# A change to a kernel

A Trainium2 kernel in raw Bass. Each change is traced through the code before it is run; then its result is given, and at the end why.

## The inputs

From the reference program:

~~~python
D_MODEL = 1024
BATCH = 1
SEQ = 512
DEPTH = 2
N_MIXERS = 2
EPS = 1e-6
NEG_INF = -1e30
HG_HEADS = 8
HG_DK = 128
HG_DV = D_MODEL // HG_HEADS
HG_CHUNK = 64
NSA_HEADS = 16
NSA_KV = 4
NSA_GROUP = NSA_HEADS // NSA_KV
NSA_HD = D_MODEL // NSA_HEADS
CMP_LEN = 32
CMP_STRIDE = 16
SEL_LEN = 64
SEL_TOPK = 16
WINDOW = 512
Q_BLOCK = 32
FORCED_SCORE = 1e4
D_FF = 2816
CONV_W = 3
DEPTH_2 = 1
D_MIX = D_MODEL
ATT_WIDTH = D_MIX // 2
POOL_WIDTH = D_MIX - ATT_WIDTH
HEAD_DIM = 64
N_HEADS = ATT_WIDTH // HEAD_DIM
IDX_HEADS = 4
IDX_DIM = 64
IDX_ROPE_DIM = 32
INDEX_TOPK = 256
POOL_WINDOWS = (2, 4, 8, 16)
N_POOL_GROUPS = len(POOL_WINDOWS)
POOL_CH = POOL_WIDTH // N_POOL_GROUPS
ROPE_THETA = 10000.0
NORM_EPS = 1e-6
Q_BLOCK_2 = 128
IN_SPLITS = (ATT_WIDTH, ATT_WIDTH, ATT_WIDTH, IDX_HEADS * IDX_DIM, IDX_DIM, IDX_HEADS, POOL_WIDTH)
IN_COLS = sum(IN_SPLITS)
_drawn_inputs = setup_inputs
def setup_inputs(seed=0):
    out = dict(first_inputs(seed))
    for name, value in second_inputs(seed + 1).items():
        if name != "x":
            out[name + "_2"] = value
    return out
def setup_inputs(seed=0):
    import zlib
    import numpy as np
    out = dict(_drawn_inputs(seed))
    spreads = {}
    factors = {'norm_mix': 4.153,
     'norm_ffn': 4.608,
     'hg_gnorm': 6.855,
     'nsa_cmp_pe': 4.018,
     'ffn_conv_b': 6.146,
     'ffn1_norm_2': 4.722,
     'mix_norm_2': 4.058,
     'q_norm_2': 8.0,
     'k_norm_2': 8.0,
     'ffn2_norm_2': 7.487,
     'pool_scale_2': 2.713}
    for name, (base, spread) in spreads.items():
        noise = np.random.default_rng([zlib.crc32(name.encode()), seed]).standard_normal(out[name].shape)
        drawn = base * np.exp(spread * noise) if base else spread * noise
        out[name] = __import__('jax').numpy.asarray(drawn.astype(out[name].dtype))
    for name, factor in factors.items():
        out[name] = (out[name] * factor).astype(out[name].dtype)
    return out
~~~

## The kernel

This version passes the check below. Parts that the changes do not touch are left out, as marked.

~~~python
import numpy as np
import concourse.bass as bass
import concourse.mybir as mybir
F32 = mybir.dt.float32
F32R = mybir.dt.float32r
I32 = mybir.dt.int32
ALU = mybir.AluOpType
ACT = mybir.ActivationFunctionType
AX = mybir.AxisListType
P = 128
S = 512
D = 1024
# ... lines 13 to 22 left out
def constants():
# ... lines 24 to 30 left out
    put("ones", np.ones((P, P)))
# ... lines 32 to 93 left out
class Kernel:
# ... lines 95 to 115 left out
    def memory(self):
        nc, sb = self.nc, self.sb
        self.free = (nc.sbuf_base + 31) // 32 * 32
        self.const = sb("const", [P, self.const_at["ones"][0] + P])
# ... lines 120 to 131 left out
        self.ps = nc.alloc_psum_tensor("ps", [P, 8, S], F32)
        self.eps, self.lb, self.oml = self.small[:, 0:1], self.small[:, 8:16], self.small[:, 16:24]
        self.first = [self.m_raw[0][:, :], self.m_raw[1][:, :]] + [self.m_acc[:, k, :] for k in (2, 3, 4)]
        self.ident, self.ones = (self.const[:, o:o + w] for o, w in (self.const_at[n] for n in ("ident", "ones")))
# ... lines 136 to 244 left out
    def plan(self):
        io, units, self.unit = self.io, [], {}
        self.vec_at, self.vec_rows = self.vectors()
        self.v = {n: self.vecs[:, t, o:o + k] for n, (t, o, k, _) in self.vec_at.items()}
        self.mod_b = self.v["ada_b"].rearrange("p (l a k) -> p l a k", l=2, a=6)
        def group(tag, pieces, width=512):
            self.unit[tag] = len(units)
            for u in range(4):
                units.append((pieces(u), width))
        def k_tiles(w, cols):
            return lambda u: [(kk, slice(0, cols.stop - cols.start), w[(2 * u + kk) * P:(2 * u + kk + 1) * P, cols])
                              for kk in range(2)]
        def both(gate_w, up_w, f0):
            cols = slice(f0 * P, f0 * P + 256)
            return lambda u: [(slice(0, 2), slice(half * 256, half * 256 + 256),
                               w[2 * u * P:(2 * u + 2) * P, cols].rearrange("(kk p) c -> p kk c", p=P))
                              for half, w in enumerate((gate_w, up_w))]
        def ffn(tag, gate_w, up_w, down_w):
            for g in range(UP_GROUPS):
                group((tag, g), both(gate_w, up_w, 2 * g))
            self.unit[tag, "down"] = len(units)
            for half in DOWN_HALVES:
                for pair in range(UP_GROUPS):
                    units.append(([(kk, slice(0, 512), down_w[(2 * pair + kk) * P:(2 * pair + kk + 1) * P, half * 512:half * 512 + 512])
                                   for kk in range(2)], 512))
        w = io["hg_w_in"][0]
        for n, base in (("f", D), ("q", 0), ("v", 2 * D), ("g", 3 * D)):
            for gi in range(2):
                group(("hg", n, gi), k_tiles(w, slice(base + gi * 512, base + gi * 512 + 512)))
        for gi in range(2):
            group(("hg_out", gi), k_tiles(io["hg_w_out"][0], slice(gi * 512, gi * 512 + 512)))
        ffn("ffn_a", io["ffn_w_up"][0][:, 0:FF], io["ffn_w_up"][0][:, FF:2 * FF], io["ffn_w_down"][0])
        w = io["nsa_w_in"][0]
        def strided(off):
            return lambda u: [(kk, slice(0, 512), w[(2 * u + kk) * P:(2 * u + kk + 1) * P, 1536:2560]
                               .rearrange("p (b c) -> p b c", b=2)[:, :, off:off + 256]) for kk in range(2)]
        for gi, pieces in enumerate((k_tiles(w, slice(1024, 1536)), k_tiles(w, slice(0, 512)), k_tiles(w, slice(512, 1024)),
                                     strided(0), strided(256), k_tiles(w, slice(2560, 2608)))):
            group(("nsa", gi), pieces, 48 if gi == 5 else 512)
        for gi in range(2):
            group(("nsa_out", gi), k_tiles(io["nsa_w_out"][0], slice(gi * 512, gi * 512 + 512)))
        ffn("ffn_b", io["ffn_w_up"][1][:, 0:FF], io["ffn_w_up"][1][:, FF:2 * FF], io["ffn_w_down"][1])
        ffn("ffn_c", io["ffn1_w_gate_2"][0], io["ffn1_w_up_2"][0], io["ffn1_w_down_2"][0])
        w = io["w_in_2"][0]
        for gi, (c0, width) in enumerate(((1536, 324), (0, 512), (512, 512), (1024, 512), (1860, 512))):
            group(("dsa", gi), k_tiles(w, slice(c0, c0 + width)), width)
        for gi in range(2):
            group(("dsa_out", gi), k_tiles(io["w_out_2"][0], slice(gi * 512, gi * 512 + 512)))
        ffn("ffn_d", io["ffn2_w_gate_2"][0], io["ffn2_w_up_2"][0], io["ffn2_w_down_2"][0])
        self.units = units
    def half(self, t, width):
        return t[:, :].rearrange("p (a b) -> p a b", a=2)[:, :, 0:width]
MOD_BESIDE = [(0, 2, 0), (0, 3, 1), (0, 4, 2), (0, 5, 3), (1, 5, 0), (1, 0, 0), (1, 1, 1), (1, 2, 2), (1, 3, 3), (1, 4, 4)]
POOL_SQUARES = ("hg", "ffn_a", "nsa", "ffn_b", "ffn_c", "dsa")
DOWN_HALVES = (1, 0)
def norm_order(tag):
    return [4, 5, 6, 7, 0, 1, 2, 3] if tag.startswith("ffn") else list(range(KD))
def norm_bank(tag):
    return 4 if tag.startswith("ffn") else 0
def sync_program(K):
    nc, sp = K.nc, K.sp
    for u in range(2 * KD):
        if u >= FIRST:
            sp.wait_ge(*K["mod_ready"].at(("first", u - FIRST)))
        nc.sync.dma_start(K.first[u % FIRST], K.io["ada_w"][0, u % KD * P:(u % KD + 1) * P, u // KD * D:(u // KD + 1) * D]) \
            .then_inc(*K.first_landed[u % FIRST].up(u, 16))
    for u, (pieces, width) in enumerate(K.units):
        if u >= RAW:
            sp.wait_ge(*K["w_low"].at(u - RAW))
        two = K.w_raw[u % RAW][:, :].rearrange("p (kk c) -> p kk c", kk=2)
        for kk, cols, src in pieces:
            nc.sync.dma_start(two[:, kk, cols], src).then_inc(*K.raw_landed[u % RAW].more(u))
    out = K.io["out"].rearrange("b (t p) d -> p (b t) d", p=P)
    for half in DOWN_HALVES:
        for t in range(TT):
            cols = slice(half * 512, half * 512 + 512)
            sp.wait_ge(*K["out_copied"].at((t, half)))
            nc.sync.dma_start(out[:, t:t + 1, cols], K.out_tok[:, t:t + 1, cols]).then_inc(*K.out_stored.more("all"))
    sp.wait_ge(*K.out_stored.at("all"))
def tensor_program(K):
    tensor_start(K)
    tensor_hgrn_in(K)
    tensor_hgrn_mix(K)
# ... lines 328 to 333 stand in the diff
    tensor_norm_rest(K, "ffn_a", 6)
# ... lines 335 to 356 stand in the diff
    for tile, n in enumerate(K.vec_rows):
        nc.tensor.transpose(K.ps[:, 4 + tile, 0:n], K.rows[0:n, tile, :], K.ident[0:n, 0:n]) \
            .then_inc(*K["vec_turned"].up(tile))
    for kt in range(KD):
        if kt >= 4:
            pe.wait_ge(*K["x_in"].at(kt - 4))
        for t in range(TT):
            ins = nc.tensor.transpose(K.ps[:, kt % 4, t * P:(t + 1) * P], K.xin[:, t, kt * P:(kt + 1) * P], K.ident)
        ins.then_inc(*K["x_turned"].up(kt))
    pe.wait_ge(*K["x_in"].at(KD - 1))
    tensor_norm_rest(K, "first", 0)
# ... lines 368 to 373 stand in the diff
                                 K.ones[:, 0:1], start=True, stop=True)
    ins.then_inc(*K["mod_summed"].up(K["mod_summed"].n))
def tensor_mod_sum(K, layer, part, bank):
    slot = next(s for l, a, s in MOD_BESIDE if (l, a) == (layer, part))
    K.pe.wait_ge(*K["mod_unit_added"].at((layer, part, KD - 1)))
    if part == 5:
        K.pe.wait_ge(*K["rstd"].at(("hg", "ln")))
    else:
        K.pe.wait_ge(*K["x_new"].at(("ffn_a", 7)))
    tensor_mod_columns(K, slot, bank, 0)
def tensor_square_sum(K, tag, kt):
    sq, order = (K.scratch["ffn_b"] if tag == "final" else K.scratch[tag])[0], norm_order(tag)
    src, start = sq[kt % 2], kt == order[0]
    if tag in POOL_SQUARES and kt == order[3]:
        K.pe.wait_ge(*K["squares_added"].at((tag, 3)))
        src, start = K.sq_sum[tag], True
    else:
        K.pe.wait_ge(*K["squared"].at((tag, kt)))
    K.nc.tensor.matmul(K.ps[:, norm_bank(tag), :], K.ones, src[:, :], start=start, stop=kt == order[-1]) \
        .then_inc(*K["x_squares_summed"].up((tag, kt)))
def tensor_norm_rest(K, tag, first):
    for kt in norm_order(tag)[first:]:
        tensor_square_sum(K, tag, kt)
def tensor_unit_products(K, tag, u, items, done=None):
    n = 0
    for at, (out, lhsT, rhs, start, stop) in enumerate(items):
        ins = K.nc.tensor.matmul(out, lhsT, rhs, start=start, stop=stop)
        last = at == len(items) - 1
        if last:
            ins.then_inc(*K["unit_multiplied"].up(u))
        elif stop and done:
            ins.then_inc(*K["feature_sum"].up((tag, n)))
        if stop and done:
            done(n)
            n += 1
    if done:
        assert n
def feature_items(K, u, banks, moving=None, count=KD, by_bank=False):
    items = []
    hi, lo = K.w_hi[u[0] % SPL], K.w_lo[u[0] % SPL]
    m_hi, m_lo = moving or (K.h_hi, K.h_lo)
    order = [(kk, n) for kk in range(2) for n in range(4)]
    for kk, n in sorted(order, key=lambda o: o[1]) if by_bank else order:
        kt, c, out = 2 * u[1] + kk, kk * 512 + n * P, K.ps[:, banks[n], :]
        items += [(out, hi[:, c:c + P], m_hi[:, kt, :], kt == 0, False), (out, hi[:, c:c + P], m_lo[:, kt, :], False, False),
                  (out, lo[:, c:c + P], m_hi[:, kt, :], False, kt == count - 1)]
    return items
def token_items(K, u, banks, width):
    items = []
    hi, lo = K.w_hi[u[0] % SPL], K.w_lo[u[0] % SPL]
    for kk in range(2):
        kt = 2 * u[1] + kk
        w = slice(kk * 512, kk * 512 + width)
        for t, b in enumerate(banks):
            out, tok = K.ps[:, b, 0:width], slice(t * P, (t + 1) * P)
            items += [(out, K.h_hi[:, kt, tok], hi[:, w], kt == 0, False), (out, K.h_lo[:, kt, tok], hi[:, w], False, False),
                      (out, K.h_hi[:, kt, tok], lo[:, w], False, kt == KD - 1)]
    return items
def tensor_group(K, h_tag, u0, banks, width=None, beside=None):
    for u in range(4):
        K.pe.wait_ge(*K["h_low"].at((h_tag, 2 * u + 1)))
        K.pe.wait_ge(*K["w_low"].at(u0 + u))
        at = (u0 + u, u)
        tensor_unit_products(K, None, u0 + u, feature_items(K, at, banks) if width is None else token_items(K, at, banks, width))
        if beside:
            beside(u)
def tensor_hgrn_in(K):
    pe = K.pe
    for i, n in enumerate("fqvg"):
        for gi in range(2):
            for b in range(4 * gi, 4 * gi + 4):
                if i:
                    evac_wait(K, pe, ("hg", "fqvg"[i - 1], b))
                elif gi:
                    pe.wait_ge(*K["vec_copied"].at(3))
                    pe.wait_ge(*K["mod_ready"].at("mod01"))
            if i == 0 and gi == 0:
                pe.wait_ge(*K["rstd"].at(("first", "ln")))
            tensor_group(K, "hg_in", K.unit["hg", n, gi], range(4 * gi, 4 * gi + 4))
def evac_wait(K, e, key):
    _, n, b = key
    by_act = n in "fg" or b % 2 == 0
    e.wait_ge(*(K["act_evac"] if by_act else K["dve_evac"]).at(key))
def tensor_hgrn_mix(K):
# ... lines 458 to 461 left out
    def scores(h, m):
# ... lines 463 to 467 left out
        for c in range(TT):
            gc = K.hg_g[r][:, c * P:(c + 1) * P]
            ins = nc.tensor.matmul(K.ps[:, r, c * P:(c + 1) * P], gc, gc if m < 7 else K.ones, start=True, stop=True)
        ins.then_inc(*K["hg_scores"].up(n))
    def turn(h):
        for src, ready, bank, what in ((K.hg_vs, "hg_value_copy", 3, "v"), (K.hg_kd, "hg_key", 4, "k")):
# ... lines 474 to 476 left out
            for c in range(TT):
                w = slice(c * P, (c + 1) * P)
                ins = nc.tensor.transpose(K.ps[:, bank, w], src[:, w], K.ident)
# ... lines 480 to 504 left out
        for after, fn in ((4, turn), (9, carry), (13, output)):
            if (n - after) % 8 == 0 and 0 <= (n - after) // 8 < KD:
                fn((n - after) // 8)
    for kt in range(KD):
        pe.wait_ge(*K["squared"].at(("head", kt)))
        nc.tensor.matmul(K.ps[:, kt, :], K.ones, K.hg_diff[kt % 2][:, :], start=True, stop=True).then_inc(*K["head_sum"].up(kt))
# ... lines 511 to 575 left out
    before = {"ffn_a": "hg", "ffn_b": "nsa", "ffn_c": "final", "ffn_d": "dsa"}[tag]
# ... lines 577 to 584 left out
def tensor_nsa_in(K):
# ... lines 586 to 588 left out
    def bias():
        pe.wait_ge(*K["c_prep"].at(("part", 1)))
        pe.wait_ge(*K["dve_evac"].at(("nsa", 4, 0)))
        for kv in range(2):
            ins = nc.tensor.matmul(K.ps[0:64, 0, kv:kv + 1], K.c_part[:, kv, :], K.ones[0:64, 0:1], start=True, stop=True)
# ... lines 594 to 720 left out
def tensor_token_to_h(K, tag, src, count):
# ... lines 722 to 730 left out
    for n in range(count):
# ... lines 732 to 887 left out
def scalar_start(K):
    nc, act = K.nc, K.act
    nc.scalar.dma_start(K.const[:, :], K.io["const"]).then_inc(*K.const_landed.more("all"))
# ... lines 891 to 927 left out
def scalar_norm_apply(K, tag, h_tag, bias, need=None):
# ... lines 929 to 943 left out
def scalar_norm(K, tag, h_tag, bias, need=None):
# ... lines 945 to 984 left out
def scalar_hgrn_mix(K):
# ... lines 986 to 1010 left out
    def keep_turned(h):
        for bank, dst, what in ((3, K.hg_vT, "v"), (4, K.hg_kdT, "k")):
# ... lines 1013 to 1016 left out
            nc.scalar.activation(dst[h % 2][:, :], K.ps[:, bank, :], ACT.Copy).then_inc(*K["hg_turned_kept"].up((h, what)))
# ... lines 1018 to 1023 left out
        for after, fn in ((1, key_exp), (2, values), (3, query_exp), (7, keep_turned), (15, keep_output)):
# ... lines 1025 to 1058 left out
def scalar_ffn(K, tag, conv=False):
# ... lines 1060 to 1168 left out
def scalar_token_to_h(K, tag, count):
    for n in range(count):
# ... lines 1171 to 1180 left out
def scalar_dsa_in(K):
    nc, act = K.nc, K.act
    count = [0]
    def index_scores(t):
        w = (t + 1) * P
        for h in range(4):
            n = count[0]
            count[0] += 1
# ... lines 1189 to 1301 left out
def vector_mod_add(K, layer, part, bank, j, bank_last=None):
    K.dve.wait_ge(*K["mod_summed"].at(MOD_SUMS.index((layer, bank_last or part))))
    K.nc.vector.tensor_tensor(K.mod[:, layer, part, :], K.ps[:, bank, j * KD:(j + 1) * KD], K.mod_b[:, layer, part, :], ALU.add) \
# ... lines 1305 to 1348 left out
def vector_norm_apply(K, tag, h_tag, scale, bias, need=None):
# ... lines 1350 to 1402 left out
def vector_hgrn_mix(K):
# ... lines 1404 to 1433 left out
    def factors(n):
        h, m, r = n // 8, n % 8, n % 3
        q, b, _, k = hgrn_flat(K, h)
# ... lines 1437 to 1469 left out
        for after, fn in ((0, key_decay), (12, states)):
# ... lines 1471 to 1494 left out
def vector_out_proj(K, tag, gain, beside=None):
# ... lines 1496 to 1506 left out
def vector_ffn(K, tag, gain, conv=None, beside=None):
# ... lines 1508 to 1718 left out
def vector_token_to_h(K, tag, count):
    for n in range(count):
# ... lines 1721 to 1735 left out
def vector_dsa_in(K):
    nc, dve = K.nc, K.dve
    rounds = iter([(t, n) for t in range(1, TT) for n in range(P // 8)])
    count = [0]
    def part(t):
        return K.mask[:, K.mask_off[t]:K.mask_off[t] + (t + 1) * P]
    def top_k_rounds(number):
        for _ in range(number):
# ... lines 1744 to 1766 left out
    def index_scores(t):
        w, m = (t + 1) * P, part(t)
        for h in range(4):
            n = count[0]
            count[0] += 1
# ... lines 1772 to 1780 left out
        dve.wait_ge(*K["index_acc"].at(count[0] - 1))
# ... lines 1782 to 1906 left out
def gpsimd_hgrn_mix(K):
# ... lines 1908 to 1914 left out
    def factors(n):
# ... lines 1916 to 1918 left out
        q, _, _, k = hgrn_flat(K, h)
# ... lines 1920 to 1938 left out
        for after, fn in ((2, key_scale), (4, query_scale)):
# ... lines 1940 to 1976 left out
    K = Kernel(nc, io, const_at, table)
# ... lines 1978 to 1984 left out
def kernel(**inputs):
# ... lines 1986 to 1988 left out
    small = const_at["ones"][0] + P
    arrays = {"const": np.ascontiguousarray(table[:, :small]), "const2": table}
# ... lines 1991 to 1998 left out
    _, counts = build({})
    nc, _ = build(counts)
    r = run_bass_kernel_spmd(nc, [{"in_" + n: a for n, a in arrays.items()}], core_ids=[0])
    return r.results[0]["out"]
~~~

## The check

Each version is built for the chip and then run in the instruction-level simulator with its race detector on. The run must end, and the outputs must be finite and agree with the reference within bounds. A version can fail by a data race, a semaphore race, a deadlock, NaN or inf, wrong values, a read of memory that it has not written, or a refusal by the build. The simulator fills memory that was never written with NaN and refuses most reads of bytes that still belong to an earlier tile. The race detector takes semaphore waits and drains, with what follows from them, as order. Queue order serves between TensorE's matmuls and transposes, except in the row-tile case below; on another engine it does not order a compute instruction's write after an earlier compute instruction's read, whatever the distance. It also counts as data races, when nothing orders them, two engines on one PSUM bank and 32-partition quadrant, reads included; two matmuls from different row tiles of one tiling mode into one bank and quadrant; and two Pool instructions in which different Q7 cores both read or both write the same 16 partitions, the cores being counted from each operand's start partition. A wait on an engine's compute instruction covers its earlier compute instructions. Most reads of SBUF or PSUM bytes last written under another tensor's name are refused, padding included.

## Change 1, to the kernel above

~~~diff
--- before.py
+++ after.py
@@ -328,6 +328,7 @@
     tensor_out_proj(K, "hg")
     tensor_norm_rest(K, "hg", 5)
     tensor_mod_sum(K, 1, 5, 0)
+    tensor_stay_busy(K, 22, 7)
     tensor_ffn(K, "ffn_a")
     for part in range(2):
         tensor_mod_sum(K, 1, part, 5 + 2 * part)
@@ -335,22 +336,31 @@
     K.pe.wait_ge(*K["mod_unit_added"].at((1, 4, KD - 1)))
     for j in range(3):
         tensor_mod_columns(K, 2 + j, 6, j)
+    tensor_stay_busy(K, 8, 7)
     tensor_nsa_in(K)
     tensor_nsa_mix(K)
     tensor_out_proj(K, "nsa")
     tensor_norm_rest(K, "nsa", 5)
+    tensor_stay_busy(K, 12, 7)
     tensor_ffn(K, "ffn_b")
     tensor_norm_rest(K, "ffn_b", 6)
+    tensor_stay_busy(K, 6, 7)
     tensor_norm_rest(K, "final", 0)
+    tensor_stay_busy(K, 12, 7)
     tensor_ffn(K, "ffn_c")
     tensor_norm_rest(K, "ffn_c", 6)
+    tensor_stay_busy(K, 14, 7)
     tensor_dsa_in(K)
     tensor_dsa_mix(K)
     tensor_out_proj(K, "dsa")
     tensor_norm_rest(K, "dsa", 5)
+    tensor_stay_busy(K, 12, 7)
     tensor_ffn(K, "ffn_d")
     for t in range(TT):
         tensor_store(K, t, 0)
+def tensor_stay_busy(K, count, bank):
+    for _ in range(count):
+        K.nc.tensor.matmul(K.ps[:, bank, 0:256], K.ones, K.const[:, :], start=True, stop=True)
 def tensor_start(K):
     nc, pe = K.nc, K.pe
     pe.wait_ge(*K.const_landed.at("all"))
@@ -368,6 +378,7 @@
     for part in range(2):
         pe.wait_ge(*K["mod_ready"].at(("first", 8 * part + 7)))
         tensor_mod_columns(K, part, 4 + part, 0)
+        tensor_stay_busy(K, 22, 7)
 def tensor_mod_columns(K, slot, bank, j):
     for n in range(KD):
         ins = K.nc.tensor.matmul(K.ps[:, bank, j * KD + n:j * KD + n + 1], K.m_acc[:, slot, n * P:(n + 1) * P],
~~~

### Trace

1. Hunks, in order.
 - Hunk 1a: 22 filler matmuls before `tensor_ffn(K, "ffn_a")`.
 - Hunk 1b: 8 before `tensor_nsa_in`, after the mod sums.
 - Hunk 1c: 12 before ffn_b; 6 and 12 around the final norm; 14 before dsa_in; 12 before ffn_d.
 - Hunk 1d: new `tensor_stay_busy`, writing `K.ps[:, bank, 0:256]` from `K.ones` and `K.const[:, :]`. It has no wait and no increment, and bank is always 7.
 - Hunk 2: 22 more per `part` inside `tensor_start`, so 44.

2. Operands. `K.const` is `[P, const_at["ones"][0] + P]`. The output is 256 wide, so the ones offset must be 128, that is, ident alone in front. Lines 24 to 30 are left out, but `ident` must also lie in `K.const`, and ident plus ones makes 256. The output is 1 KiB of fp32 inside one 2 KiB bank, on 128 partitions, both operands from SBUF. `pe.wait_ge(*K.const_landed.at("all"))` stands at the head of `tensor_start`, so the constants are written. Legal as far as printed.

3. Semaphores. The fillers increment nothing, so no count moves. `start=True` clears the written bits of bank 7 only. An accumulation open in bank 7 across a filler would be harmed, but each filler call stands between whole phases. The square sums accumulate in bank 0 or 4 by `norm_bank`. No wait is added, so no new cycle arises.

4. Hunk 2. Does anyone still read bank 7? The `vec_rows` transposes write `K.ps[:, 4 + tile, 0:n]`; `K["vec_copied"].at(3)` points to four tiles, so tile 3 sits in bank 7. The printed wait for its copy is in `tensor_hgrn_in`, later than the fillers. Before them come `x_in` of KD-1, the squares of "first", and `mod_ready` of ("first", 7). The existing write to bank 4 at part 0 needs tile 0's copy to be ordered through one of those waits. If the four copies stand together, tile 3 is covered as well. The copying lines are left out, so this place stays open.

5. Hunk 1a. Before the fillers PE waits for `squared` of ("hg", 7) in the last square sum, then `rstd` of ("hg", "ln"). The square of tile 7 depends on its new x, which depends on the projection's bank having been read. That closes ordinary projection reads; the mod sum for part 5 uses bank 0, not 7.

6. Hunk 1b, by hand. `tensor_mod_sum(K, 1, part, 5 + 2 * part)`:
 - part 0: bank 5, columns 0 to 7.
 - part 1: bank 7, columns 0 to 7, then `mod_summed` is raised.
 The reader is `vector_mod_add`, which waits on `mod_summed` and then reads `K.ps[:, bank, j * KD:(j + 1) * KD]` on VectorE. The bank for layer 1, part 1 is 7. The fillers write bank 7, columns 0 to 255, over those very sums.

7. What orders that read before the fillers? After the part 1 sum PE issues `tensor_norm_rest(K, "ffn_a", 6)`, whose order [4,5,6,7,0,1,2,3] from index 6 gives kt 2 and kt 3, with waits on `squared` of ("ffn_a", 2) and ("ffn_a", 3). Then comes `mod_unit_added` of (1, 4, 7), and three `tensor_mod_columns` into bank 6, without a wait. None of these names the mod add for (1, 1).

8. Could one cover it indirectly? The squares of kt 2 and 3 follow from x_new of the down projection's half 0. They need no layer 1 modulation, which serves the norm apply afterwards. `mod_unit_added` of (1, 4, 7) concerns accumulation in `m_acc`, also independent of the part 1 sum. Cover would exist only if VectorE's unseen order put the (1, 1) add before x_new of tile 2 or 3, or before that unit add. That order is left out. It would stall VectorE on a PE sum issued after every ffn_a matmul, so it looks unlikely.

9. In the version before, the next writes after the bank 6 columns were those of `tensor_nsa_in`. Its entry lines are left out, but `tensor_group` waits on `h_low`, and h follows from the modulation being added. The new fillers run ahead of that wait. PE queue order orders only PE's own writes against each other, not VectorE's read.

10. Remaining places. Before ffn_b, ffn_c, dsa_in and ffn_d, the preceding `squared` waits cover the residual reads of bank 7 in the same manner as step 5; no mod sum in bank 7 is printed there. The deciding reader lines are partly left out.

11. Weighing. The firmest finding is the filler before `tensor_nsa_in`: it overwrites the (1, 1) sums in bank 7 with no printed wait on VectorE's read. Step 4 is a second, weaker possibility, earlier in the program. Both are PSUM races. In time VectorE may well read first, so values could survive, but the detector would report the unordered pair. The forecast is a data race.

Verdict before the run: it fails with a data race (chance of passing: 21 in 100).

### Result

The version failed with a data race.

~~~text
PsumBankConflict: PSUM bank conflict (core 0): PE WRITE(ps) and the earlier DVE READ(ps) both use PSUM bank 7, partitions 0-31, and nothing orders them: the earlier instruction is DVE instruction #647 and engine PE is only synchronized with DVE instructions through #645.
Prior Instruction I-18198 : DVE TensorTensor wait:S[mod_summed]>=9 out=[dt.float32@mod_64_set+56:[[96, 128], [1, 8]]] in=[dt.float32@ps_set+3584:[[4096, 128], [1, 8]], dt.float32@vecs_66_set+56:[[512, 128], [1, 8]]] op=AluOpType.add  update:S[mod_ready]++1
Current Instruction I-4947 :  PE Matmult out=[dt.float32@ps_set+3584:[[4096, 128], [1, 256]]] in=[dt.float32@const_49_set:[[256, 128], [1, 256]], dt.float32@const_49_set+128:[[256, 128], [1, 128]]] start_tensor_calc=True stop_tensor_calc=True tile_size=(128, 128) tile_position=(0, 0) 
~~~

## Trying a fix

Step 6 found this fault. DVE #647 is the layer 1, part 1 add, reading `ps` bank 7 at element 3584; PE I-4947, a filler, is synchronized only through #645. The eight fillers need a bank whose readers PE already awaits: likely bank 0, freed by `x_new` before `squared` of ("ffn_a", 3).

~~~diff
--- before.py
+++ after.py
@@ -337,5 +337,5 @@
     for j in range(3):
         tensor_mod_columns(K, 2 + j, 6, j)
-    tensor_stay_busy(K, 8, 7)
+    tensor_stay_busy(K, 8, 0)
     tensor_nsa_in(K)
     tensor_nsa_mix(K)
~~~

Bank 7 keeps its sums until VectorE has read them. Squares in bank 4 and mod sums in banks 5 and 7 suggest that the down projection's half 0 uses banks 0 to 3, so the waits for tiles 2 and 3 should cover bank 0's reads. No count or space changes. The risks are a different left-out bank assignment and a hidden race at a later bank 7 filler; residual tiles appear covered there, so passing is likely. Chance of passing: 85 in 100.

The patched version passed the check.

The run confirms that bank 0 is free for these eight fillers and that no later filler in bank 7 trips the check; the patched version was not run on a chip. It cures the fault by taking the write off the live sums, adds no order and gives up nothing of the change. The layout of the down projection's banks and the waits said to cover bank 0 were guesses at left-out lines. The pass shows only that bank 0 is ordered, not by which wait.

## Why change 1 failed

The deciding rule is from the check, and the PSUM page of the Trainium skill agrees: two engines on one bank and quadrant need an order, reads included. Before the change, the `h_low` wait in `tensor_group`, called from `tensor_nsa_in`, supplied it; the entry lines of `tensor_nsa_in` are left out. On a chip the sums could be overwritten before the add, or the accesses could collide, which that page says raises an error and returns wrong data; not run.

The trace in hindsight. Steps 6 and 7 decided it, and both hold. Step 8 rested on VectorE's unprinted order ("looks unlikely"); the message settles it, with cover ending two instructions short of the read. Step 2's inferred offset of 128 for ones is confirmed by the operand `const_49_set+128` and the row of 256. Step 4's doubt about the tile 3 copy, and the places of steps 5 and 10, rested on left-out lines. The patched version keeps all those fillers in bank 7, so the check finds no fault there. Step 9 took the order from the `h_low` wait in `tensor_group`, which is printed; the entry lines of `tensor_nsa_in` stay unprinted.

To carry over. When filler matmuls without a wait are added, look up the last read or write of their PSUM bank and quadrants by each other engine, and find a PE wait, issued before the filler, that covers that access directly or through other waits. Small side sums parked in the bank count as well as the main products.
